# A change to a kernel

A Trainium2 kernel in raw Bass. Each change is traced through the code before it is run; then its result is given, and at the end why.

## The inputs

From the reference program:

~~~python
D_MODEL = 1024
BATCH = 1
SEQ = 128
DEPTH = 2
DEC_BATCH = 1
DEC_SEQ = 512
PAST_LEN = 128
GRID_W = 64
HEAD_DIM = 64
NA_HEADS = 4
NA_WIN_ROWS = 8
NA_WIN_COLS = 16
NA_QCOLS = 16
NA_KCOLS = 32
POOL_GROUPS = 4
POOL_GW = 64
POOL_WINDOWS = (2, 4, 8, 16)
MLA_HEADS = 4
MLA_Q_RANK = 256
MLA_KV_RANK = 128
MLA_NOPE = 64
MLA_ROPE = 32
MLA_V = 64
SWA_HEADS = 4
SWA_KV_HEADS = 2
SWA_WINDOW = 128
SWA_BLOCK = 128
D_FF = 4 * D_MODEL
Q_BLOCK = 128
ROPE_THETA = 10000.0
EPS = 1e-6
NEG = -1e30
IN_SIZES = (NA_HEADS * HEAD_DIM, NA_HEADS * HEAD_DIM, NA_HEADS * HEAD_DIM,
            POOL_GROUPS * POOL_GW,
            MLA_Q_RANK, MLA_KV_RANK, MLA_ROPE,
            SWA_HEADS * HEAD_DIM, SWA_KV_HEADS * HEAD_DIM, SWA_KV_HEADS * HEAD_DIM)
IN_COLS = sum(IN_SIZES)
MIX_WIDTH = NA_HEADS * HEAD_DIM + POOL_GROUPS * POOL_GW + MLA_HEADS * MLA_V + SWA_HEADS * HEAD_DIM
kernel_name = 'hybrid_dit_parallel_heads_step'
~~~

The reference program's inputs, by name, type and shape:

~~~text
x_prompt: float32 [1, 128, 1024]
x_sample: float32 [1, 512, 1024]
cache_na_k: float32 [1, 2, 128, 4, 64]
cache_na_v: float32 [1, 2, 128, 4, 64]
cache_mla_ckv: float32 [1, 2, 128, 128]
cache_mla_kpe: float32 [1, 2, 128, 32]
cache_swa_k: float32 [1, 2, 128, 2, 64]
cache_swa_v: float32 [1, 2, 128, 2, 64]
c: float32 [1, 1024]
c_ctx: float32 [1024]
norm1: float32 [2, 1024]
norm2: float32 [2, 1024]
w_ada: float32 [2, 1024, 6144]
b_ada: float32 [2, 6144]
w_in: float32 [2, 1024, 1952]
w_out: float32 [2, 1024, 1024]
na_q_norm: float32 [2, 64]
na_k_norm: float32 [2, 64]
na_rpb: float32 [2, 4, 15, 31]
pool_w: float32 [2, 4, 64, 64]
pool_scale: float32 [2, 256]
mla_q_a_norm: float32 [2, 256]
mla_w_uq: float32 [2, 256, 384]
mla_kv_norm: float32 [2, 128]
mla_w_ukv: float32 [2, 128, 512]
mla_q_norm: float32 [2, 96]
mla_k_norm: float32 [2, 96]
swa_q_norm: float32 [2, 64]
swa_k_norm: float32 [2, 64]
swa_sink: float32 [2, 4]
mlp_w1: float32 [2, 1024, 4096]
mlp_w2: float32 [2, 4096, 1024]
~~~

## The kernel

This version passes the check below. Parts that the changes do not touch are left out, as marked.

~~~python
from contextlib import ExitStack
import numpy as np
import concourse.bass as bass
from concourse import mybir
ALU = mybir.AluOpType
ACT = mybir.ActivationFunctionType
AX_X = mybir.AxisListType.X
F32 = mybir.dt.float32
F32R = mybir.dt.float32r
P = 128
D = 1024
KC = D // P
DEPTH = 2
CTX, LAT, PAST = 128, 512, 128
NTOK = CTX + LAT
NT = NTOK // P
# ... lines 17 to 19 left out
ROWS = LAT // GRID_W
HD = 64
D_FF = 4 * D
EPS = 1e-6
# ... lines 24 to 27 left out
EDGE = P + REACH
KV_RANK, Q_RANK, NOPE, ROPE, DV = 128, 256, 64, 32, 64
# ... lines 30 to 40 stand in the diff
ADA_GROUPS = (2, 0, 3, 1)
OWN, OVER_MIX, FIRST, ROOM = 2, 2, 6, 10
# ... lines 43 to 55 left out
def ada_before(u):
    return [v for v in range(u) if ada_place(v) == ada_place(u)]
# ... lines 58 to 64 stand in the diff
         "mla_q_norm": 96, "mla_k_norm": 96, "mla_kv_norm": 128, "swa_sink": 4}
GAIN_AT = dict(zip(GAINS, np.cumsum([0, *GAINS.values()])[:-1].tolist()))
NGAIN = sum(GAINS.values())
# ... lines 68 to 74 stand in the diff
            for j in range(2):
                out += [(l, "w1", g + 1, j)] * (g + 1 < GROUPS) + [(l, "w2", g, j)]
# ... lines 77 to 89 left out
def psum_steps():
    proj, trans, acc = [], [], []
    trans += [("x", c, "dve") for c in range(2)] + [("vec", l, "act") for l in range(DEPTH)]
# ... lines 93 to 99 stand in the diff
        trans += [(l, n, h, "act") for n in ("naq", "nak", "swq") for h in range(2)] + [(l, "swk", 0, "act")]
        acc += [(l, "win", c, "act") for c in range(2)] + [(l, "mix", c, "dve") for c in range(2)]
# ... lines 102 to 114 left out
        self.at = {s[:-1]: i for i, s in enumerate(steps)}
# ... lines 116 to 120 left out
        self.eng, self.own, self.count = eng, own, {}
    def __call__(self, ins, sem=None):
        sem = self.own if sem is None else sem
# ... lines 124 to 127 left out
def hybrid_kernel(nc, a, o):
    units = weight_units()
    proj, trans, acc = psum_steps()
    proj_at = {s: i for i, s in enumerate(proj)}
# ... lines 132 to 135 left out
        before = sum(2 if p[1] == "C" else 1 for p in pairs[:i])
# ... lines 137 to 139 left out
    def at(name, off, shape, dt=F32):
        size = int(np.prod(shape[1:]))
        assert off + size <= room, (name, off + size, room)
        return nc.alloc_sbuf_tensor_at(name, shape, dt, offset=base + 4 * off)
# ... lines 144 to 152 left out
    w_hi = sb("w_hi", [P, 2, WU], F32R)
    w_lo = sb("w_lo", [P, 2, WU], F32R)
# ... lines 155 to 162 left out
    gains = sb("gains", [P, NGAIN])
# ... lines 164 to 169 left out
    vcol = sb("vcol", [P, DEPTH, NVEC])
# ... lines 171 to 173 left out
    cexp = sb("cexp", [P, 16])
    hstat = sb("hstat", [P, 24])
# ... lines 176 to 183 left out
    A0 = top[0]
    x_in = at("x_in", A0, [P, NT, D])
    vec_in = at("vec_in", A0 + NT * D, [P, DEPTH, P])
# ... lines 187 to 211 left out
    c_v = at("c_v", A0 + 5632, [P, NT + 1, 256])
    T0 = A0 + 7168
    cq_st = at("cq_st", T0, [P, NT, Q_RANK])
    ckv_st = at("ckv_st", T0 + 8480, [P, NT, KV_RANK + ROPE])
    q_st = at("q_st", T0, [P, NT, 4 * QK])
    k_st = at("k_st", T0 + 2080, [P, NT + 1, 4, QK])
    cqT_hi = at("cqT_hi", T0 + 4384, [P, 2, NTOK], F32R)
# ... lines 219 to 231 stand in the diff
    a_k = at("a_k", A0 + 2560, [P, 2, NTOK + PAST])
    a_v = at("a_v", A0 + 4096, [P, NCB, 2, 256])
# ... lines 234 to 237 left out
    d_v = at("d_v", A0 + 11520, [P, NT + 1, P])
    T1 = A0 + 12288
# ... lines 240 to 246 stand in the diff
    pool_band = at("pool_band", T1 + 2560, [P, 4, 2, EDGE])
    H_HI, H_LO = KC * NTOK, 2 * KC * NTOK
# ... lines 249 to 255 stand in the diff
        ps = ctx.enter_context(nc.psum_tensor("ps", [P, 4096], F32))
        rpb_pad = nc.dram_tensor("rpb_pad", (DEPTH, 60, 64), F32).ap()
        nav_rows = nc.dram_tensor("nav_rows", (DEPTH, LAT, 256), F32).ap()
        def sem(name):
            return ctx.enter_context(nc.semaphore(name))
        x_in_dma, vec_dma, const_dma, gain_dma = sem("x_in_dma"), sem("vec_dma"), sem("const_dma"), sem("gain_dma")
        cache_dma, pool_w_dma = sem("cache_dma"), sem("pool_w_dma")
        w_dma = [sem("w_dma0"), sem("w_dma1")]
# ... lines 264 to 269 left out
        out_st0, out_st1, out_ckv = sem("out_st0"), sem("out_st1"), sem("out_ckv")
        out_y = sem("out_y")
        consts_set = sem("consts_set")
# ... lines 273 to 278 stand in the diff
        w_hi_ready, p_read, t_act, m_act = sem("w_hi_ready"), sem("p_read"), sem("t_act"), sem("m_act")
        cond_exp, ada_rows, sq_ready, sqrt_ready = sem("cond_exp"), sem("ada_rows"), sem("sq_ready"), sem("sqrt_ready")
        h_hi_ready, st_sq, st_sqrt, t_hi = sem("h_hi_ready"), sem("st_sq"), sem("st_sqrt"), sem("t_hi")
# ... lines 282 to 284 left out
        w_lo_ready, t_dve, m_dve, y_read = sem("w_lo_ready"), sem("t_dve"), sem("m_dve"), sem("y_read")
        cond_ready, ada_reduced, tok_ready = sem("cond_ready"), sem("ada_reduced"), sem("tok_ready")
# ... lines 287 to 289 left out
        h_lo_ready, st_mean, st_normed = sem("h_lo_ready"), sem("st_mean"), sem("st_normed")
# ... lines 291 to 297 left out
        def bank(b, n=512):
            return ps[:, 512 * b:512 * b + n]
# ... lines 300 to 304 left out
        def trans_view(i, width):
            b = 2 if i % 2 == 0 else 6
            if trans[i][0] == "out":
                b = 2 * (i % 2)
            return ps[:, 512 * b:512 * b + width]
# ... lines 310 to 324 left out
        def nav_tile(l, b, j):
# ... lines 326 to 332 stand in the diff
            return 1 if is_plain(n) else NBLK.get(units[n][1], 1)
        def splits(n, b=None):
            return sum(blocks_of(m) for m in range(n)) + (blocks_of(n) if b is None else b + 1)
# ... lines 336 to 384 left out
        def wait_unit_done(eng, n):
            u = units[n]
            l, kind = u[0], u[1]
            if kind in ("w1", "w2"):
                g, j = u[2], u[3]
                if kind == "w1":
                    eng.wait_ge(plain_done, 2 * PLAIN * l + 2 * j + 2)
                else:
                    eng.wait_ge(y_done, (l * GROUPS + g) * KC + 4 * j + 4)
            elif kind == "wo":
# ... lines 395 to 410 stand in the diff
                return k_st[:, :, :, :].rearrange("p t h w -> p (t h) w")
            b = {"naq": 0, "nak": 1, "nav": 0, "swq": 1, "swkv": 0}[n]
            if n == "swkv":
# ... lines 414 to 423 stand in the diff
                return sq_k[:, :].rearrange("p (g w) -> p g w", w=NOPE)
# ... lines 425 to 456 left out
        def wait_ada(eng, u):
            eng.wait_ge(ada_dma[ada_place(u)], 16 * (len(ada_before(u)) + 1))
# ... lines 459 to 465 stand in the diff
        ONE_BANK = [(("turn", k // 5), None) if k % 5 == 4 else (None, ("unit", k - k // 5)) for k in range(20)]
# ... lines 467 to 489 left out
        def build_table(do, eng, b, sem):
# ... lines 491 to 494 left out
            do(eng.tensor_tensor(a_table[b][:, :, :, :], bias, mask.broadcast_to([P, 4, 8, KCOLS]), ALU.add), sem)
# ... lines 496 to 503 stand in the diff
                if n >= 2:
                    sp.wait_ge(w_lo_ready, splits(n - 2))
                u = units[n]
                l, kind = u[0], u[1]
                dst = w_raw[:, n % 2, :]
                if kind == "up":
                    sp.dma_start(dst[:, 0:768].rearrange("p (k c) -> p k c", k=2),
                                 a["mla_w_uq"][l].rearrange("(k p) c -> p k c", p=P)).then_inc(w_dma[n % 2], 16)
                    sp.dma_start(dst[:, 768:1280], a["mla_w_ukv"][l]).then_inc(w_dma[n % 2], 16)
                    return
                if kind == "w2":
                    g, j = u[2], u[3]
                    src = a["mlp_w2"][l, 512 * g:512 * g + 512, 512 * j:512 * j + 512]
                    sp.dma_start(dst.rearrange("p (k c) -> p k c", k=GC),
                                 src.rearrange("(k p) c -> p k c", p=P)).then_inc(w_dma[n % 2], 16)
                    return
                if kind == "wo":
                    src = a["w_out"][l, :, UW * u[2]:UW * u[2] + UW]
                    dst = dst.rearrange("p (k c) -> p k c", k=KC)
                    sp.dma_start(dst[:, 0:6, :], src[0:768].rearrange("(k p) c -> p k c", p=P)).then_inc(w_dma[n % 2], 16)
                    for h in range(2):
                        r = 768 + P * h
# ... lines 526 to 531 stand in the diff
                else:
                    src = a["w_in"][l, :, COLS[kind]:COLS[kind] + unit_width(n) // KC]
                sp.dma_start(dst[:, 0:unit_width(n)].rearrange("p (k c) -> p k c", k=KC),
                             src.rearrange("(k p) c -> p k c", p=P)).then_inc(w_dma[n % 2], 16)
# ... lines 536 to 542 left out
            def load_adas(first, ks):
                for k in ks:
# ... lines 545 to 554 stand in the diff
            sp.wait_ge(t_done, trans_ix.at[("x", KC - 1)] + 1)
# ... lines 556 to 562 left out
            for l in range(DEPTH):
# ... lines 564 to 573 left out
                for name, w in GAINS.items():
                    sp.dma_start(gains[:, GAIN_AT[name]:GAIN_AT[name] + w],
                                 a[name][l].unsqueeze(0).broadcast_to([P, w])).then_inc(gain_dma, 16)
# ... lines 577 to 581 left out
                for g in range(4):
# ... lines 583 to 592 stand in the diff
                sp.dma_start(a_vx[:, 1, :], a["cache_na_v"][0, l].rearrange("t h d -> t (h d)")).then_inc(ad_cache_dma, 16)
                sp.dma_start(d_v[:, NT, :], a["cache_swa_v"][0, l].rearrange("t h d -> t (h d)")).then_inc(ad_cache_dma, 16)
                sp.wait_ge(rpb_dma, 32 * DEPTH)
                for r in range(ROWS):
                    src = bass.AP(rpb_pad.tensor, offset=(60 * l + 4 * r) * 64, ap=[[1, QC], [64, 32], [1, 48]])
# ... lines 598 to 679 left out
        def _(act):
            do = Linked(act, act_chain)
            def copy(out, in_, sem=None, scale=None):
                if scale is None:
                    do(nc.scalar.activation(out, in_, ACT.Copy), sem)
                else:
                    do(nc.scalar.activation(out, in_, ACT.Copy, scale=scale), sem)
            def split_hi(n):
                if n >= len(units):
                    return
                act.wait_ge(w_dma[n % 2], dma_count(n))
                if n >= 2:
                    wait_unit_done(act, n - 2)
                w = unit_width(n)
                copy(w_hi[:, n % 2, 0:w], w_raw[:, n % 2, 0:w], w_hi_ready)
# ... lines 695 to 709 left out
            def ada_ticks(first, ks):
                for k in ks:
                    ada_tick(first, k)
# ... lines 713 to 725 left out
            def first_norm(l):
                if l:
                    load_sqrt()
                    for c in range(KC):
                        act.wait_ge(y_read, (l * GROUPS - 1) * KC + c + 1)
# ... lines 731 to 736 stand in the diff
                    root_x(0)
# ... lines 738 to 740 left out
                    split_hi(0)
# ... lines 742 to 749 stand in the diff
                else:
                    parts = (("b11", 0, 0, CTX, 0), ("b11", 1, CTX, HALF, CTX), ("b12", 1, 0, HALF, HALF))
                for k, (name, m, s, e, at0) in enumerate(parts):
                    do(nc.scalar.activation(x_of("raw", name)[:, c // 2, s:e], xT[:, c, at0:at0 + e - s], ACT.Copy,
                                            scale=acol[:, c, m:m + 1]), x_scaled if k != 1 else None)
# ... lines 755 to 773 left out
            def evacuate(l, n, t, dst, src_cols):
                i = proj_at[(l, n, t)]
                act.wait_ge(p_done, i + 1)
# ... lines 777 to 793 stand in the diff
            def root(l, n):
                act.wait_ge(st_mean, norm_at(l, n) + 1)
                do(nc.scalar.activation(hstat[:, :], hstat[:, :], ACT.Sqrt), st_sqrt)
            def turn(l, n, part):
# ... lines 798 to 806 stand in the diff
                    copy(c_k[0:QK, part, :], trans_view(i, NTOK + PAST)[0:QK], t_act, scale=gcol[0:QK, 1:2])
                elif n == "naq":
                    v = trans_view(i, NTOK)
                    copy(a_q[:, part, 0:CTX], v[:, 0:CTX])
                    copy(a_q[:, part, CTX:NTOK].rearrange("p (b r c) -> p r b c", b=NCB, r=ROWS),
                         v[:, CTX:NTOK].rearrange("p (r b c) -> p r b c", r=ROWS, b=NCB), t_act)
                elif n == "swq":
                    v = trans_view(i, NTOK)
                    r = 64 * part
                    copy(d_q[r:r + 64, 0, :], v[0:64])
                    copy(d_q[r:r + 64, 1, :], v[64:128], t_act)
                elif n == "nak":
                    copy(a_k[:, part, :], trans_view(i, NTOK + PAST), t_act)
                else:
                    copy(d_k[:, :], trans_view(i, NTOK + PAST), t_act)
            def attention(l, kind_list, behind_exps={}):
# ... lines 823 to 855 left out
                for j in range(len(todo) + lag + 1):
# ... lines 857 to 866 left out
                    if kind_list == "AD" and j < len(todo):
# ... lines 868 to 873 stand in the diff
            for l in range(DEPTH):
# ... lines 875 to 881 stand in the diff
            for l in range(DEPTH):
                U = 45 * l
                late = 48 * l + 16
                first_norm(l)
                def unit(n, name, dst, cols, root_of=None, tiles=NT, split=True, first=0):
                    if split:
                        split_hi(U + n + 1)
                    for t in range(first, tiles):
# ... lines 890 to 917 stand in the diff
                def naq(first, tiles):
                    unit(3, "naq", lambda t: st[:, 0, t, :], 256, first=first, tiles=tiles, split=False)
# ... lines 920 to 1043 left out
        def _(dve):
            do = Linked(dve, dve_chain)
            V = nc.vector
            def f32(ap):
                return ap.bitcast(F32)
            def split_lo(n):
                if n >= len(units):
                    return
                dve.wait_ge(w_hi_ready, splits(n))
                w = unit_width(n)
                do(V.tensor_tensor(w_lo[:, n % 2, 0:w], w_raw[:, n % 2, 0:w], f32(w_hi[:, n % 2, 0:w]),
                                   ALU.subtract), w_lo_ready)
# ... lines 1056 to 1078 left out
            def ada_ticks(first, ks):
                for k in ks:
                    ada_tick(first, k)
# ... lines 1082 to 1136 left out
            def h_of(l):
# ... lines 1138 to 1147 left out
                for c in range(KC):
                    if c == 2:
                        ada_ticks(48 * l, turn_slice(l, 1))
# ... lines 1151 to 1156 stand in the diff
                        ada_ticks(48 * l, turn_slice(l, 3))
# ... lines 1158 to 1164 left out
                        lo(c - 2)
# ... lines 1166 to 1173 stand in the diff
                hs = hstat[:, 0:g]
                if n == "swkv":
                    hs = hs.rearrange("p (t h) -> p t h", h=2)
                do(V.tensor_reduce(hs, sq_of(n), AX_X, ALU.add))
                do(V.tensor_scalar(hstat[:, :], hstat[:, :], 1.0 / w, EPS, ALU.mult, ALU.add), st_mean)
                dve.wait_ge(st_sqrt, norm_at(l, n) + 1)
                do(V.reciprocal(hstat[:, :], hstat[:, :]))
                shape = list(x.shape)
                do(V.tensor_tensor(x, x, hs.unsqueeze(len(shape) - 1).broadcast_to(shape), ALU.mult))
# ... lines 1183 to 1189 stand in the diff
                if n == "swq":
# ... lines 1191 to 1209 left out
            def rope_tables():
                for tab, name in ((rope_q, "mla_q_norm"), (rope_k, "mla_k_norm")):
                    row = gain_row(name).broadcast_to([P, 4, ROPE])
                    do(V.tensor_tensor(tab[:, 0], rope_c[:, 0], row, ALU.mult))
# ... lines 1214 to 1222 stand in the diff
                do(V.tensor_tensor(k_rope[:, 0], kpe[:, 1:NT], rope_k[:, 0], ALU.mult))
# ... lines 1224 to 1245 left out
            def norm_q(l, beside_root):
# ... lines 1247 to 1253 stand in the diff
                x = st_of("q")
                do(V.tensor_tensor(x[:, :, NOPE:QK], q_rope[:, :, :, :].rearrange("p t h w -> p (t h) w"),
                                   hs.unsqueeze(2).broadcast_to([P, 20, ROPE]), ALU.mult))
                dve.wait_ge(out_ckv, 32 * (l + 1))
                do(V.tensor_tensor(x[:, :, 0:NOPE], x[:, :, 0:NOPE], hs.unsqueeze(2).broadcast_to([P, 20, NOPE]), ALU.mult),
                   st_normed)
            def norm_k(l):
                dve.wait_ge(st_sq, norm_at(l, "k") + 1)
# ... lines 1262 to 1265 left out
                dve.wait_ge(st_sqrt, norm_at(l, "k") + 1)
# ... lines 1267 to 1269 left out
            def turn(l, n, part):
# ... lines 1271 to 1281 stand in the diff
                def maximum_c(i, pair, h):
# ... lines 1283 to 1337 left out
            def add_gated(d, gate, b, sem):
# ... lines 1339 to 1342 left out
                do(V.scalar_tensor_tensor(x, lat_part, gate[:, 1:2], x, ALU.mult, ALU.add), sem)
# ... lines 1344 to 1349 left out
            dve.wait_ge(cond_exp, 1)
            dve.wait_ge(consts_set, 1)
# ... lines 1352 to 1358 stand in the diff
            do(V.memset(hstat[:, :], 1.0))
            for l in range(DEPTH):
# ... lines 1361 to 1365 left out
                invert(2 * l)
# ... lines 1367 to 1396 stand in the diff
                split_lo(U + 5)
# ... lines 1398 to 1562 left out
        def _(pe):
# ... lines 1564 to 1643 left out
            def ada_ticks(first, ks):
                for k in ks:
                    ada_tick(first, k)
# ... lines 1647 to 1668 left out
            def first_norm(l):
                wait_read(trans_ix, did["t"] - 1, t_act, t_dve)
                wait_read(trans_ix, did["t"] - 2, t_act, t_dve)
                if l:
# ... lines 1673 to 1676 left out
                    ada_ticks(48 * l, range(4, 7))
# ... lines 1678 to 1717 stand in the diff
                for t in tiles:
                    i = proj_at[(l, name, t)]
                    assert i == did["p"]
                    if i >= 2:
                        pe.wait_ge(p_read, i - 1)
                    tok = slice(P * t, P * t + P)
                    if name == "uq":
                        w = [x[:, s, 0:768].rearrange("p (k c) -> p k c", k=2) for x in (w_hi, w_lo)]
                        x, cols, kk = (cqT_hi[:, :, tok], cqT_lo[:, :, tok]), 4 * QK, 2
                    elif name == "ukv":
                        w = [x[:, s, 768:1280].rearrange("p (k c) -> p k c", k=1) for x in (w_hi, w_lo)]
                        x = [y[:, tok].unsqueeze(1) for y in (ckvT_hi, ckvT_lo)]
                        cols, kk = 512, 1
                    else:
                        w = [x[:, s, 0:unit_width(n)].rearrange("p (k c) -> p k c", k=KC) for x in (w_hi, w_lo)]
                        x, cols, kk = (h_hi[:, :, tok], h_lo[:, :, tok]), unit_width(n) // KC, KC
                    for k in range(kk) if half is None else range(4 * half, 4 * half + 4):
                        for q, (p, r) in enumerate(((0, 0), (1, 0), (0, 1))):
                            last = M.matmul(bank(proj_bank(i))[:, 0:cols], x[p][:, k, :], w[r][:, k, :],
                                            start=k == 0 and q == 0, stop=k == kk - 1 and q == 2)
                    if half == 0:
                        continue
                    last.then_inc(p_done, 1)
                    did["p"] += 1
# ... lines 1742 to 1780 left out
                def turn(i, pair):
                    pe.wait_ge(p_normed, i + 1)
                    if i > todo[0][0]:
                        pe.wait_ge(pt_ready, i)
                    for h in range(2):
                        for j in range(keys_of(pair[0], pair[1])):
                            c = 2048 + 512 * h + P * j if j < 4 else 3072 + P * h
                            last = M.transpose(ps[:, c:c + P], probs(i, pair)[:, h, P * j:P * j + P], ident[:, :])
                    last.then_inc(turned, 1)
# ... lines 1790 to 1822 left out
            def turn_result(c):
                pe.wait_ge(y_read, KC * (DEPTH * GROUPS - 1) + c + 1)
                transpose_step(("out", c), [(xT[:, c, P * t:P * t + P], P * t) for t in range(NT)])
            pe.wait_ge(consts_set, 1)
            pe.wait_ge(x_in_dma, 32)
# ... lines 1828 to 1834 stand in the diff
            for l in range(DEPTH):
                U = 45 * l
                if l:
# ... lines 1838 to 1863 stand in the diff
                    transpose_step((l, "k", h), [(k_st[:, t, h, :], P * t) for t in range(NT + 1)])
                pe.wait_ge(st_normed, norm_at(l, "q") + 1)
                q_head(0)
                q_head(1)
                project(l, U + 3, "naq", range(1))
                q_head(2)
                q_head(3)
                pe.wait_ge(st_normed, norm_at(l, "k") + 1)
                for h in range(4):
                    k_head(h)
                pe.wait_ge(ada_reduced, 12 * l + 8)
# ... lines 1875 to 2073 left out
        for half in range(2):
# ... lines 2075 to 2117 left out
~~~

## The check

Each version is built for the chip and then run in the instruction-level simulator with its race detector on. The run must end, and the outputs must be finite and agree with the reference within bounds. A version can fail by a data race, a semaphore race, a deadlock, NaN or inf, wrong values, a read of memory that it has not written, or a refusal by the build. The simulator fills memory that was never written with NaN and refuses most reads of bytes that still belong to an earlier tile.

## Change 1, to the kernel above

~~~diff
--- before.py
+++ after.py
@@ -30,11 +30,12 @@
 QK = NOPE + ROPE
 SCALE = HD ** -0.5
 SCALE_C = QK ** -0.5
-COLS = {"naq": 0, "nak": 256, "nav": 512, "pool": 768, "cq": 1024, "ckv": 1280, "swq": 1440, "swkv": 1696}
+COLS = {"naq": 0, "nak": 256, "nav": 512, "pool": 768, "cq": 1024, "swq": 1440, "swkv": 1696}
 KPE = 1408
 UW = 256
 WU = KC * UW
 CKV_W = 160
+MLA_W = 256 + CKV_W
 GROUPS = 8
 GC = D_FF // P // GROUPS
 AR, AC = 4, 256
@@ -58,7 +59,7 @@
 CQ_BANKS = (4, 5, 0, 6, 7)
 NCB, QC, KCOLS = 4, 16, 32
 KEY_START = [min(max(min(max(QC * b - 8, 0), GRID_W - 16), 0), GRID_W - KCOLS) for b in range(NCB)]
-R_ADA, R_N1, R_N2, R_PS, R_C, NVEC = 0, 48, 56, 64, 66, 82
+R_ADA, R_N1, R_N2, R_PS, R_C, R_QA, R_KV, NVEC = 0, 48, 56, 64, 66, 82, 84, 85
 SHIFT1, SCALE1, GATE1, SHIFT2, SCALE2, GATE2 = (8 * i for i in range(6))
 H_DVE = (0, 1, 4, 6)
 GAINS = {"na_q_norm": 64, "na_k_norm": 64, "swa_q_norm": 64, "swa_k_norm": 64, "mla_q_a_norm": 256,
@@ -68,7 +69,8 @@
 def weight_units():
     out = []
     for l in range(DEPTH):
-        out += [(l, n) for n in ("cq", "ckv", "up", "naq", "nak", "nav", "swq", "swkv", "pool")]
+        out += [(l, "cq", half) for half in range(2)]
+        out += [(l, n) for n in ("up", "naq", "nak", "nav", "swq", "swkv", "pool")]
         out += [(l, "wo", j) for j in range(D // UW)]
         out += [(l, "w1", 0, j) for j in range(2)]
         for g in range(GROUPS):
@@ -93,7 +95,7 @@
     trans += [("x", c, "dve") for c in range(2, KC)]
     for l in range(DEPTH):
         acc += [(l, "sum1", "dve")] * (l > 0) + [(l, "rstd", "act")]
-        for n in ("cq", "ckv", "uq", "ukv", "naq", "nak", "nav", "swq", "swkv", "pool"):
+        for n in ("cq", "uq", "ukv", "naq", "nak", "nav", "swq", "swkv", "pool"):
             proj += [(l, n, t) for t in range(NT + (n == "ukv"))]
         trans += [(l, "cq", 0, "dve"), (l, "cq", 1, "dve"), (l, "ckv", 0, "dve")]
         trans += [(l, n, h, "act") for n in ("q", "k") for h in range(4)]
@@ -219,13 +221,16 @@
     cqT_lo = at("cqT_lo", T0 + 5664, [P, 2, NTOK], F32R)
     ckvT_hi = at("ckvT_hi", T0 + 6944, [P, NTOK + PAST], F32R)
     ckvT_lo = at("ckvT_lo", T0 + 7712, [P, NTOK + PAST], F32R)
+    kv_out = at("kv_out", T0 + 9280, [P, KV_RANK])
     sq_cq = at("sq_cq", T0 + 2080, [P, NT, Q_RANK])
+    sq_ckv = at("sq_ckv", T0 + 3360, [P, NT, KV_RANK + ROPE])
     sq_up = at("sq_up", T0 + 4384, [P, NT * 4 * QK])
     sq_k = at("sq_k", T0 + 6304, [P, (NT + 1) * 4 * NOPE])
     R0 = A0 + 2560
     q_rope, q_rope_sin = at("q_rope", R0, [P, NT, 4, ROPE]), at("q_rope_sin", R0 + 640, [P, 4, 4, ROPE])
     rope_q, rope_k = at("rope_q", R0 + 1152, [P, 2, 4, ROPE]), at("rope_k", R0 + 1408, [P, 2, 4, ROPE])
     k_rope, kpe_stat = at("k_rope", R0 + 1664, [P, 2, 4, ROPE]), at("kpe_stat", R0 + 1920, [P, 8])
+    kv_scale, eps_q = at("kv_scale", R0 + 1928, [P, 8]), at("eps_q", R0 + 1936, [P, 8])
     pr_c = at("pr_c", T0, [P, 2, 2, NT * P])
     pt_c = at("pt_c", T0 + 2560, [P, 2, 2, NT * P])
     a_q = at("a_q", A0, [P, 2, NTOK])
@@ -240,7 +245,7 @@
     st = at("st", T1, [P, 2, NT, 256])
     sq_st = at("sq_st", T1 + 2560, [P, NT, 256])
     rope_tmp_q = at("rope_tmp_q", A0 + 8192, [P, 2, 4, 4, HD])
-    rope_tmp_k = [at("rope_tmp_k0", T1 + 3904, [P, 4, 2, HD]), at("rope_tmp_k1", A0 + 10752, [P, 4, 2, HD])]
+    rope_tmp_k = [at("rope_tmp_k0", T1 + 3896, [P, 4, 2, HD]), at("rope_tmp_k1", A0 + 10752, [P, 4, 2, HD])]
     pr_a = [at(f"pr_a{i}", off, [P, 2, 512]) for i, off in enumerate((T1, T1 + 1024, A0 + 1280))]
     pt_a = at("pt_a", T1 + 2048, [P, 2, 2, 512])
     pool_u = at("pool_u", A0 + 1280, [P, NT, 256])
@@ -249,7 +254,7 @@
     pool_d = [at("pool_d0", H_HI + 4 * NTOK, [P, NTOK]), at("pool_d1", H_HI + 5 * NTOK, [P, NTOK])]
     a_table = [at(f"a_table{i}", h + c * NTOK, [P, 4, 8, KCOLS])
                for i, (h, c) in enumerate(((H_LO, 6), (H_HI, 6), (H_LO, 4), (H_HI, 4)))]
-    ada_row = at("ada_row", A0 + 16704, [P, 512])
+    ada_row = at("ada_row", A0 + 16696, [P, 512])
     y_out = at("y_out", A0, [P, NT, D])
     ctx = ExitStack()
     with ctx:
@@ -273,6 +278,7 @@
         pool_chain = sem("pool_chain")
         dv_ready = sem("dv_ready")
         t_done, p_done, m_done, y_done = sem("t_done"), sem("p_done"), sem("m_done"), sem("y_done")
+        cq_half, ckv_read = sem("cq_half"), sem("ckv_read")
         ada_used, ada_turned = sem("ada_used"), sem("ada_turned")
         scored, turned, pv_done = sem("scored"), sem("turned"), sem("pv_done")
         act_chain = sem("act_chain")
@@ -326,7 +332,7 @@
             return bass.AP(nav_rows.tensor, offset=(l * LAT + 4 * j * GRID_W + KEY_START[b]) * 256,
                            ap=[[GRID_W * 256, 4], [256, 32], [1, 256]])
         def unit_width(n):
-            return {"up": 1280, "ckv": KC * CKV_W}.get(units[n][1], WU)
+            return {"up": 1280, "cq": KC // 2 * MLA_W}.get(units[n][1], WU)
         def is_plain(n):
             return units[n][1] == "w1" and units[n][2] == 0
         def blocks_of(n):
@@ -395,16 +401,14 @@
                 eng.wait_ge(m_done, acc_ix.at[(l, "wo", 2 * u[2] + 1)] + 1)
             elif kind == "up":
                 eng.wait_ge(p_done, proj_at[(l, "ukv", NT)] + 1)
+            elif kind == "cq" and u[2] == 0:
+                eng.wait_ge(cq_half, l + 1)
             else:
                 eng.wait_ge(p_done, proj_at[(l, kind, NT - 1)] + 1)
-        NORMS = ("cq", "ckv", "q", "k", "naq", "nak", "swq", "swkv")
+        NORMS = ("ckv", "q", "k", "naq", "nak", "swq", "swkv")
         def norm_at(l, n):
             return l * len(NORMS) + NORMS.index(n)
         def st_of(n):
-            if n == "cq":
-                return cq_st[:, :, :]
-            if n == "ckv":
-                return ckv_st[:, :, 0:KV_RANK]
             if n == "q":
                 return q_st[:, :, :].rearrange("p t (h w) -> p (t h) w", w=QK)
             if n == "k":
@@ -414,10 +418,6 @@
                 return st[:, b, :, 0:128].rearrange("p t (h w) -> p t h w", w=HD)
             return st[:, b, :, :].rearrange("p t (h w) -> p (t h) w", w=HD)
         def sq_of(n):
-            if n == "cq":
-                return sq_cq[:, :, :]
-            if n == "ckv":
-                return sq_cq[:, :, 0:KV_RANK]
             if n == "q":
                 return sq_up[:, :].rearrange("p (g w) -> p g w", w=QK)
             if n == "k":
@@ -459,7 +459,7 @@
         IN_ATTENTION, EARLY = 20, 2
         LAG = {"C": 2, "AD": 3}
         def late_ticks(l, stage):
-            cuts = (0, 0, 4, 8, 14, 18)
+            cuts = (0, 0, 2, 4, 6, 10, 18)
             return range(cuts[stage], cuts[stage + 1])
         TWO_BANKS = [(("turn", (k - 5) // 4) if k >= 5 and k % 4 == 1 else None, ("unit", k) if k < 16 else None)
                      for k in range(18)]
@@ -496,8 +496,6 @@
         block = ctx.enter_context(nc.Block())
         @block.sync
         def _(sp):
-            def row(ap, n):
-                return ap.rearrange("(r c) -> r c", r=n)
             def load_weights(n):
                 if n >= len(units):
                     return
@@ -526,6 +524,12 @@
                         sp.dma_start(dst[HD * h:HD * h + HD, 6:8, :], src[r:r + P].rearrange("(k p) c -> p k c", p=HD))\
                           .then_inc(w_dma[n % 2], 16)
                     return
+                if kind == "cq":
+                    k = D // 2 * u[2]
+                    src = a["w_in"][l, k:k + D // 2, COLS["cq"]:COLS["cq"] + MLA_W]
+                    sp.dma_start(dst[:, 0:unit_width(n)].rearrange("p (k c) -> p k c", k=KC // 2),
+                                 src.rearrange("(k p) c -> p k c", p=P)).then_inc(w_dma[n % 2], 16)
+                    return
                 if kind == "w1":
                     c = 512 * u[2] + UW * u[3]
                     src = a["mlp_w1"][l, :, c:c + UW]
@@ -545,10 +549,6 @@
                     load_ada(first + k)
             sp.dma_start(x_in[:, 0, :], a["x_prompt"][0]).then_inc(x_in_dma, 16)
             sp.dma_start(x_in[:, 1:NT, :], a["x_sample"][0].rearrange("(t p) d -> p t d", p=P)).then_inc(x_in_dma, 16)
-            for l in range(DEPTH):
-                for r, src, n in ((R_ADA, a["b_ada"][l], 48), (R_N1, a["norm1"][l], 8), (R_N2, a["norm2"][l], 8),
-                                  (R_PS, a["pool_scale"][l], 2), (R_C, a["c_ctx"], 8), (R_C + 8, a["c"][0], 8)):
-                    sp.dma_start(vec_in[r:r + n, l, :], row(src, n)).then_inc(vec_dma, 16)
             load_adas(0, range(8))
             load_weights(0)
             load_adas(0, range(8, AFTER_X))
@@ -583,10 +583,11 @@
                     q = 64 * (g % 2)
                     sp.dma_start(pool_w[q:q + 64, g // 2, q:q + 64], a["pool_w"][l, g]).then_inc(pool_w_dma, 16)
                 load_weights(U + 2)
-                load_adas(48 * l + 16, range(8))
+                load_adas(48 * l + 16, range(6))
                 load_weights(U + 3)
+                load_adas(48 * l + 16, range(6, 12))
                 load_weights(U + 4)
-                load_adas(48 * l + 16, range(8, 16))
+                load_adas(48 * l + 16, range(12, 16))
                 for n in (5, 6):
                     load_weights(U + n)
                 sp.wait_ge(pv_done, pair_at[(l, "C", 3, 1)] + 1)
@@ -731,6 +732,7 @@
                         square_x(2 * l, c)
                     ada_ticks(48 * l, range(5))
                     root_x(2 * l)
+                    split_hi(45 * l + 1)
                     take_rstd(l)
                     ada_ticks(48 * l, range(5, 10))
                 else:
@@ -742,8 +744,11 @@
                 h_halves(2 * l, range(1))
                 ada_ticks(48 * l, range(10, 15))
                 h_halves(2 * l, range(1, 4))
+                if l == 0:
+                    split_hi(1)
                 ada_ticks(48 * l, range(15, 20))
                 h_halves(2 * l, range(4, KC))
+                split_hi(45 * l + 2)
             def scale_halves(l, c):
                 if c % 2:
                     parts = (("b22", 1, 0, HALF, HALF), ("b21", 0, 0, CTX, 0), ("b21", 1, CTX, HALF, CTX))
@@ -777,17 +782,21 @@
                 src = bank(proj_bank(i))
                 if n == "ukv":
                     v = src.rearrange("p (h c) -> p h c", h=4)
-                    copy(k_st[:, t, :, 0:NOPE], v[:, :, 0:NOPE])
-                    copy(c_v[:, t, :].rearrange("p (h d) -> p h d", h=4), v[:, :, NOPE:NOPE + DV], p_read)
+                    s = kv_scale[:, t:t + 1] if t < NT else None
+                    copy(k_st[:, t, :, 0:NOPE], v[:, :, 0:NOPE], scale=s)
+                    copy(c_v[:, t, :].rearrange("p (h d) -> p h d", h=4), v[:, :, NOPE:NOPE + DV], p_read, scale=s)
                 else:
                     copy(dst, src[:, 0:src_cols], p_read)
             def square(l, n):
                 i = norm_at(l, n)
                 if i and n != "k":
                     act.wait_ge(st_mean, i)
+                if n == "ckv":
+                    act.wait_ge(ckv_read, NT * (l + 1))
+                    do(nc.scalar.activation(sq_ckv[:, :, :], ckv_st[:, :, :], ACT.Square))
+                    do(nc.scalar.activation(sq_cq[:, :, :], cq_st[:, :, :], ACT.Square), st_sq)
+                    return
                 out, x = sq_of(n), st_of(n)
-                if n == "ckv":
-                    out, x = sq_cq[:, :, 0:KV_RANK + ROPE], ckv_st[:, :, :]
                 if n == "k":
                     x = k_st[:, :, :, 0:NOPE].rearrange("p t h w -> p (t h) w")
                 do(nc.scalar.activation(out, x, ACT.Square), st_sq)
@@ -798,9 +807,11 @@
                 i = trans_ix.at[(l, n, part)]
                 act.wait_ge(t_done, i + 1)
                 if n == "cq":
-                    copy(cqT_hi[:, part, :], trans_view(i, NTOK), t_hi)
+                    copy(cqT_hi[:, part, :], trans_view(i, NTOK), t_hi, scale=vcol[:, l, R_QA + part:R_QA + part + 1])
                 elif n == "ckv":
-                    copy(ckvT_hi[:, :], trans_view(i, NTOK + PAST), t_hi)
+                    v = trans_view(i, NTOK + PAST)
+                    copy(ckvT_hi[:, 0:NTOK], v[:, 0:NTOK], scale=vcol[:, l, R_KV:R_KV + 1])
+                    copy(ckvT_hi[:, NTOK:NTOK + PAST], v[:, NTOK:NTOK + PAST], t_hi)
                 elif n == "q":
                     copy(c_q[0:QK, part, :], trans_view(i, NTOK)[0:QK], t_act, scale=gcol[0:QK, 0:1])
                 elif n == "k":
@@ -868,6 +879,13 @@
                         exps(*todo[j])
             def square_tokens(t):
                 do(nc.scalar.activation(x_sq[:, :], x_in[:, t, :], ACT.Square, accum_out=tok_rstd[:, t:t + 1]), x_squared)
+            def row(ap, n):
+                return ap.rearrange("(r c) -> r c", r=n)
+            for l in range(DEPTH):
+                for r, src, n in ((R_ADA, a["b_ada"][l], 48), (R_N1, a["norm1"][l], 8), (R_N2, a["norm2"][l], 8),
+                                  (R_PS, a["pool_scale"][l], 2), (R_C, a["c_ctx"], 8), (R_C + 8, a["c"][0], 8),
+                                  (R_QA, a["mla_q_a_norm"][l], 2), (R_KV, a["mla_kv_norm"][l], 1)):
+                    act.dma_start(vec_in[r:r + n, l, :], row(src, n)).then_inc(vec_dma, 16)
             act.wait_ge(x_in_dma, 32)
             square_tokens(0)
             square_tokens(1)
@@ -875,7 +893,7 @@
                 i = trans_ix.at[("vec", l)]
                 act.wait_ge(t_done, i + 1)
                 copy(vcol[:, l, :], trans_view(i, NVEC), t_act)
-            do(nc.scalar.activation(cexp[:, :], vcol[:, 0, R_C:NVEC], ACT.Exp, scale=-1.0), cond_exp)
+            do(nc.scalar.activation(cexp[:, :], vcol[:, 0, R_C:R_C + 16], ACT.Exp, scale=-1.0), cond_exp)
             for t in range(2, NT):
                 square_tokens(t)
             load_sqrt()
@@ -890,28 +908,27 @@
                         evacuate(l, name, t, dst(t), cols)
                         if t == 1 and root_of:
                             root(l, root_of)
-                unit(0, "cq", lambda t: cq_st[:, t, :], 256)
-                square(l, "cq")
+                unit(0, "cq", lambda t: cq_st[:, t, :], 256, split=False)
                 ada_ticks(late, late_ticks(l, 1))
-                unit(1, "ckv", lambda t: ckv_st[:, t, :], 160, "cq")
-                square(l, "ckv")
                 turn(l, "cq", 0)
                 turn(l, "cq", 1)
-                split_hi(U + 3)
+                ada_ticks(late, late_ticks(l, 2))
+                turn(l, "ckv", 0)
+                square(l, "ckv")
+                ada_ticks(late, late_ticks(l, 3))
+                unit(2, "uq", lambda t: q_st[:, t, :], 4 * QK, tiles=2, split=False)
                 root(l, "ckv")
-                ada_ticks(late, late_ticks(l, 2))
-                unit(2, "uq", lambda t: q_st[:, t, :], 4 * QK, tiles=3, split=False)
+                unit(2, "uq", lambda t: q_st[:, t, :], 4 * QK, first=2, split=False)
+                square(l, "q")
+                ada_ticks(late, late_ticks(l, 4))
                 act.wait_ge(st_normed, norm_at(l, "ckv") + 1)
-                act.dma_start(o["mla_ckv_new"][0, l], ckv_st[:, 0, 0:KV_RANK]).then_inc(out_ckv, 16)
+                unit(2, "ukv", lambda t: None, 0, None, NT + 1, split=False)
+                act.dma_start(o["mla_ckv_new"][0, l], kv_out[:, :]).then_inc(out_ckv, 16)
                 act.dma_start(o["mla_kpe_new"][0, l], ckv_st[:, 0, KV_RANK:KV_RANK + ROPE]).then_inc(out_ckv, 16)
-                turn(l, "ckv", 0)
-                unit(2, "uq", lambda t: q_st[:, t, :], 4 * QK, first=3, split=False)
-                unit(2, "ukv", lambda t: None, 0, None, NT + 1, split=False)
-                square(l, "q")
-                ada_ticks(late, late_ticks(l, 3))
                 square(l, "k")
                 root(l, "q")
-                ada_ticks(late, late_ticks(l, 4))
+                split_hi(U + 3)
+                ada_ticks(late, late_ticks(l, 5))
                 split_hi(U + 4)
                 act.wait_ge(gcol_dma, 32 * (l + 1))
                 act.wait_ge(rpb_dma, 32 * DEPTH)
@@ -1151,6 +1168,8 @@
                         if l == 0:
                             split_lo(0)
                     if c == 4:
+                        if l == 0:
+                            split_lo(1)
                         ada_ticks(48 * l, turn_slice(l, 2))
                         scales(nrm, 4, 4)
                     if c == 6:
@@ -1166,8 +1185,7 @@
                 lo(KC - 2)
                 lo(KC - 1)
             def norm(l, n):
-                gain, w, g = {"cq": ("mla_q_a_norm", 256, 5), "ckv": ("mla_kv_norm", 128, 5),
-                              "naq": ("na_q_norm", HD, 20), "nak": ("na_k_norm", HD, 20),
+                gain, w, g = {"naq": ("na_q_norm", HD, 20), "nak": ("na_k_norm", HD, 20),
                               "swq": ("swa_q_norm", HD, 20), "swkv": ("swa_k_norm", HD, 10)}[n]
                 x = st_of(n)
                 dve.wait_ge(st_sq, norm_at(l, n) + 1)
@@ -1183,7 +1201,7 @@
                 row = gains[:, GAIN_AT[gain]:GAIN_AT[gain] + w]
                 for _ in shape[1:-1]:
                     row = row.unsqueeze(1)
-                last = n in ("cq", "ckv", "naq", "nak")
+                last = n in ("naq", "nak")
                 do(V.tensor_tensor(x, x, row.broadcast_to(shape), ALU.mult), st_normed if last else None)
                 if last:
                     return
@@ -1214,9 +1232,24 @@
                     for s in range(2):
                         do(V.tensor_tensor(turned_halves(tab[:, 1], s), turned_halves(rope_c[:, 1], s),
                                            turned_halves(row, 1 - s), ALU.mult))
+            def norm_latents(l):
+                dve.wait_ge(st_sq, norm_at(l, "ckv") + 1)
+                do(V.tensor_reduce(hstat[:, 0:NT], sq_ckv[:, :, 0:KV_RANK], AX_X, ALU.add))
+                do(V.tensor_scalar(hstat[:, :], hstat[:, :], 1.0 / KV_RANK, EPS, ALU.mult, ALU.add), st_mean)
+                do(V.tensor_reduce(kpe_stat[:, 0:NT], sq_ckv[:, :, KV_RANK:KV_RANK + ROPE], AX_X, ALU.add))
+                do(V.tensor_reduce(eps_q[:, 0:NT], sq_cq[:, :, :], AX_X, ALU.add))
+                do(V.tensor_scalar(eps_q[:, 0:NT], eps_q[:, 0:NT], EPS / Q_RANK, EPS * EPS, ALU.mult, ALU.add))
+                dve.wait_ge(st_sqrt, norm_at(l, "ckv") + 1)
+                do(V.reciprocal(kv_scale[:, 0:NT], hstat[:, 0:NT]))
+                row = gains[:, GAIN_AT["mla_kv_norm"]:GAIN_AT["mla_kv_norm"] + KV_RANK]
+                do(V.scalar_tensor_tensor(kv_out[:, :], ckv_st[:, 0, 0:KV_RANK], kv_scale[:, 0:1], row, ALU.mult, ALU.mult),
+                   st_normed)
+            def take_ckv(l):
+                for t in range(NT):
+                    dve.wait_ge(p_read, proj_at[(l, "cq", t)] + 1)
+                    do(V.tensor_copy(ckv_st[:, t, :], bank(CQ_BANKS[t])[:, UW:MLA_W]), ckv_read)
             def rope_of_k():
                 kpe, old = ckv_st[:, :, KV_RANK:KV_RANK + ROPE], cache_in[:, 128:160].unsqueeze(1)
-                do(V.tensor_reduce(kpe_stat[:, 0:NT], sq_cq[:, :, KV_RANK:KV_RANK + ROPE], AX_X, ALU.add))
                 do(V.tensor_tensor(k_rope[:, 0, 0:1, :], old, old, ALU.mult))
                 do(V.tensor_reduce(kpe_stat[:, NT:NT + 1], k_rope[:, 0, 0:1, :], AX_X, ALU.add))
                 do(V.tensor_scalar(kpe_stat[:, 0:NT + 1], kpe_stat[:, 0:NT + 1], 1.0 / QK, EPS, ALU.mult, ALU.add))
@@ -1247,7 +1280,9 @@
                 dve.wait_ge(st_sq, norm_at(l, "q") + 1)
                 hs = hstat[:, 0:20]
                 do(V.tensor_reduce(hs, sq_of("q"), AX_X, ALU.add))
-                do(V.tensor_scalar(hstat[:, :], hstat[:, :], 1.0 / QK, EPS, ALU.mult, ALU.add), st_mean)
+                each = hs.rearrange("p (t h) -> p t h", h=4)
+                do(V.scalar_tensor_tensor(each, each, 1.0 / QK, eps_q[:, 0:NT].unsqueeze(2).broadcast_to([P, NT, 4]),
+                                          ALU.mult, ALU.add), st_mean)
                 beside_root()
                 dve.wait_ge(st_sqrt, norm_at(l, "q") + 1)
                 do(V.reciprocal(hstat[:, :], hstat[:, :]))
@@ -1271,11 +1306,14 @@
                 i = trans_ix.at[(l, n, part)]
                 dve.wait_ge(t_hi, 3 * l + {"cq": 0, "ckv": 2}[n] + part + 1)
                 if n == "cq":
-                    do(V.tensor_tensor(cqT_lo[:, part, :], trans_view(i, NTOK), f32(cqT_hi[:, part, :]),
-                                       ALU.subtract), t_dve)
+                    do(V.scalar_tensor_tensor(cqT_lo[:, part, :], trans_view(i, NTOK), vcol[:, l, R_QA + part:R_QA + part + 1],
+                                              f32(cqT_hi[:, part, :]), ALU.mult, ALU.subtract), t_dve)
                 else:
-                    do(V.tensor_tensor(ckvT_lo[:, :], trans_view(i, NTOK + PAST), f32(ckvT_hi[:, :]),
-                                       ALU.subtract), t_dve)
+                    v = trans_view(i, NTOK + PAST)
+                    do(V.scalar_tensor_tensor(ckvT_lo[:, 0:NTOK], v[:, 0:NTOK], vcol[:, l, R_KV:R_KV + 1],
+                                              f32(ckvT_hi[:, 0:NTOK]), ALU.mult, ALU.subtract))
+                    do(V.tensor_tensor(ckvT_lo[:, NTOK:NTOK + PAST], v[:, NTOK:NTOK + PAST],
+                                       f32(ckvT_hi[:, NTOK:NTOK + PAST]), ALU.subtract), t_dve)
             def attention(l, kind_list):
                 lag = LAG[kind_list]
                 todo = [(pair_at[(l, *p)], p) for kind in kind_list for p in attention_pairs(kind)]
@@ -1352,7 +1390,7 @@
             do(V.tensor_scalar(cexp[:, :], cexp[:, :], 1.0, None, ALU.add))
             do(V.reciprocal(cexp[:, :], cexp[:, :]))
             do(V.tensor_tensor(cond[:, :, 0:2].rearrange("p k m -> p m k"),
-                               vcol[:, 0, R_C:NVEC].rearrange("p (m k) -> p m k", m=2),
+                               vcol[:, 0, R_C:R_C + 16].rearrange("p (m k) -> p m k", m=2),
                                cexp[:, :].rearrange("p (m k) -> p m k", m=2), ALU.mult), cond_ready)
             for c in range(4, KC):
                 take_x(c)
@@ -1367,30 +1405,32 @@
                 if l == 0:
                     ada_ticks(0, range(5))
                     scales(0, 0, 4)
+                else:
+                    split_lo(U + 1)
                 late = 48 * l + 16
                 h_of(l)
+                split_lo(U + 2)
+                take_ckv(l)
                 dve.wait_ge(const_dma, 64)
                 dve.wait_ge(gain_dma, 16 * len(GAINS) * (l + 1))
                 dve.wait_ge(cache_dma, 64 * (l + 1))
-                split_lo(U + 1)
-                split_lo(U + 2)
                 ada_ticks(late, late_ticks(l, 1))
-                norm(l, "cq")
                 rope_tables()
                 turn(l, "cq", 0)
                 turn(l, "cq", 1)
-                norm(l, "ckv")
                 ada_ticks(late, late_ticks(l, 2))
+                turn(l, "ckv", 0)
+                ada_ticks(late, late_ticks(l, 3))
+                norm_latents(l)
                 rope_of_k()
-                turn(l, "ckv", 0)
                 place_rope_of_k()
                 rope_of_q(l, 0, 3)
                 rope_of_q(l, 3, NT)
+                norm_q(l, lambda: ada_ticks(late, late_ticks(l, 4)))
                 split_lo(U + 3)
-                ada_ticks(late, late_ticks(l, 3)[0:2])
-                norm_q(l, lambda: ada_ticks(late, late_ticks(l, 3)[2:]))
+                ada_ticks(late, late_ticks(l, 5)[0:4])
                 norm_k(l)
-                ada_ticks(late, late_ticks(l, 4))
+                ada_ticks(late, late_ticks(l, 5)[4:])
                 split_lo(U + 4)
                 attention(l, "C")
                 norm(l, "naq")
@@ -1678,40 +1718,43 @@
                     pe.wait_ge(y_read, did["y"])
                     spread_rstd(l)
                     ada_ticks(48 * l, range(7, 16))
-                    project_cq(l, 45 * l, range(1))
+                    project_cq(l, range(1))
                     ada_ticks(48 * l, range(16, 19))
-                    project_cq(l, 45 * l, range(1, 2))
+                    project_cq(l, range(1, 2))
                     ada_ticks(48 * l, range(19, 20))
-                    project_cq(l, 45 * l, range(2, KC))
+                    project_cq(l, range(2, KC))
                 else:
                     ada_ticks(0, range(4))
                     spread_rstd(0)
                     ada_ticks(0, range(4, 15))
-                    project_cq(0, 0, range(2))
+                    project_cq(0, range(1))
                     ada_ticks(0, range(15, 19))
-                    project_cq(0, 0, range(2, 3))
+                    project_cq(0, range(1, 2))
                     ada_ticks(0, range(19, 20))
-                    project_cq(0, 0, range(3, KC))
-            def project_cq(l, n, ks):
-                s = n % 2
-                pe.wait_ge(w_lo_ready, splits(n))
-                w = [x[:, s, :].rearrange("p (k c) -> p k c", k=KC) for x in (w_hi, w_lo)]
+                    project_cq(0, range(2, KC))
+            def project_cq(l, ks):
                 if ks[0] == 0:
                     if did["p"]:
                         pe.wait_ge(p_read, did["p"])
                     wait_read(acc_ix, acc_ix.at[(l, "rstd")], m_act, m_dve)
                     if l:
                         wait_read(acc_ix, acc_ix.at[(l, "sum1")], m_act, m_dve)
+                half = KC // 2
                 for k in ks:
+                    n = 45 * l + k // half
+                    pe.wait_ge(w_lo_ready, splits(n))
+                    w = [x[:, n % 2, 0:half * MLA_W].rearrange("p (k c) -> p k c", k=half) for x in (w_hi, w_lo)]
                     pe.wait_ge(h_lo_ready, l * KC + k + 1)
                     for t in range(NT):
                         tok = slice(P * t, P * t + P)
                         for q, (x, r) in enumerate(((h_hi, 0), (h_lo, 0), (h_hi, 1))):
-                            last = M.matmul(bank(CQ_BANKS[t])[:, 0:UW], x[:, k, tok], w[r][:, k, :],
+                            last = M.matmul(bank(CQ_BANKS[t])[:, 0:MLA_W], x[:, k, tok], w[r][:, k % half, :],
                                             start=k == 0 and q == 0, stop=k == KC - 1 and q == 2)
                         if k == KC - 1:
                             last.then_inc(p_done, 1)
                             did["p"] += 1
+                    if k == half - 1:
+                        last.then_inc(cq_half, 1)
             def project(l, n, name, tiles=range(NT), half=None):
                 s = n % 2
                 pe.wait_ge(w_lo_ready, splits(n))
@@ -1828,7 +1871,7 @@
             for c in range(KC):
                 transpose_step(("x", c), [(x_in[:, t, P * c:P * c + P], P * t) for t in range(NT)])
                 if c == 1:
-                    pe.wait_ge(vec_dma, 16 * 6 * DEPTH)
+                    pe.wait_ge(vec_dma, 16 * 8 * DEPTH)
                     for l in range(DEPTH):
                         transpose_step(("vec", l), [(vec_in[0:NVEC, l, :], 0)])
             pe.wait_ge(cond_ready, 1)
@@ -1838,26 +1881,25 @@
                     pe.wait_ge(u_read, 6 * SEVEN * l)
                 first_norm(l)
                 late = 48 * l + 16
-                project(l, U + 1, "ckv", range(1))
-                pe.wait_ge(p_read, proj_at[(l, "cq", NT - 1)] + 1)
+                pe.wait_ge(p_read, proj_at[(l, "cq", 1)] + 1)
+                pe.wait_ge(ckv_read, NT * l + 2)
                 pe.wait_ge(ada_reduced, 12 * l + 4)
                 ada_ticks(late, late_ticks(l, 1))
-                project(l, U + 1, "ckv", range(1, NT))
-                pe.wait_ge(st_normed, norm_at(l, "cq") + 1)
+                pe.wait_ge(p_read, proj_at[(l, "cq", NT - 1)] + 1)
+                pe.wait_ge(ckv_read, NT * (l + 1))
                 for c in range(2):
                     transpose_step((l, "cq", c), [(cq_st[:, t, P * c:P * c + P], P * t) for t in range(NT)])
                 ada_ticks(late, late_ticks(l, 2))
-                pe.wait_ge(t_dve, KC + 3 * l + 2)
-                project(l, U + 2, "uq", range(3))
-                pe.wait_ge(st_normed, norm_at(l, "ckv") + 1)
                 pe.wait_ge(cache_dma, 64 * (l + 1))
                 transpose_step((l, "ckv", 0), [(ckv_st[:, t, 0:P], P * t) for t in range(NT)]
                                + [(cache_in[:, 0:P], NTOK)])
-                project(l, U + 2, "uq", range(3, NT))
+                ada_ticks(late, late_ticks(l, 3))
+                pe.wait_ge(t_dve, KC + 3 * l + 2)
+                project(l, U + 2, "uq")
+                ada_ticks(late, late_ticks(l, 4))
                 pe.wait_ge(t_dve, KC + 3 * l + 3)
                 project(l, U + 2, "ukv", range(NT + 1))
-                ada_ticks(late, late_ticks(l, 3))
-                ada_ticks(late, late_ticks(l, 4))
+                ada_ticks(late, late_ticks(l, 5))
                 def q_head(h):
                     transpose_step((l, "q", h), [(q_st[:, t, QK * h:QK * h + QK], P * t) for t in range(NT)])
                 def k_head(h):
~~~

### Trace

**Step 1. Hunks in order.**
- COLS loses "ckv"; `MLA_W` = 416. Vector rows R_QA = 82, R_KV = 84, NVEC = 85.
- Units "cq"/"ckv" become `(l,"cq",0)`, `(l,"cq",1)`; the "ckv" projection goes.
- New buffers `kv_out`, `sq_ckv`, `kv_scale`, `eps_q`; `rope_tmp_k0` and `ada_row` move down 8 words.
- New semaphores `cq_half`, `ckv_read`; NORMS drops "cq"; late cuts become (0,0,2,4,6,10,18).
- SP: a load for "cq"; vector DMAs move to ACT; ada loads regrouped.
- ACT: splits move into `first_norm`; gains become transpose scales; `kv_scale` scales ukv; units, squares and DMAs reorder.
- DVE: `take_ckv`, `norm_latents`, `eps_q` in `norm_q`, scaled lo parts, new order.
- PE: `project_cq` with 416 columns, `vec_dma` 256, new order.

**Step 2. Space.** `vcol` was 2·82·4 = 656 bytes and is now 680, 24 more. The fixed-address tail ends 8 words (32 bytes) lower, at A0+16696+512 = A0+17208. `base` and `room` are left out; the shift covers 24 bytes, and also 656→680 rounded to 32-byte units (672→704). `rope_tmp_k0` spans A0+16184..16696 and touches `ada_row` without overlap; `sq_st` ends at A0+16128.

`kv_out` is A0+16448..16576, directly behind `ckv_st` (T0+8480+800 = T0+9280). It shares bytes with `rope_tmp_k0`, examined in step 8. `sq_ckv` is T0+3360..4160, after `sq_cq` and inside `k_st` (T0+2080..4384).

**Step 3. Are vector rows and counts right?** Each layer issues 8 DMAs, so 16·8·2 = 256 matches `16 * 8 * DEPTH`, the total of all increments. `row(...,2)` gives rows 82 and 83 and the KV gain gives row 84; all 85 rows are written before the transpose of `vec_in[0:NVEC]`. The condition slice is now `R_C:R_C + 16`, still 16 columns. Whether SP's removed `row` has another use lies in lines left out.

**Step 4. Weights for cq.** Width is 4·416 = 1664, within 2048. Columns 1024..1439 hold cq, ckv and kpe. Two units replace two, so U = 45·l holds. For k = 0 n = 45l, for k = 3 still 45l, for k = 4 and 7 n = 45l+1 with `k % half` 0 and 3. The output of 416 fp32 fits one bank, and each bank has one group with `start` only at k = 0, q = 0. The Trainium skill's PSUM page makes that start clear the whole bank's bits, harmless with one group per bank.

Slot reuse: `split_hi(U+2)` waits on `cq_half >= l+1`, incremented by the last matmul of k = 3; the TensorE page has matmuls complete in program order. `split_hi(U+3)` waits p_done for cq tile 4.

**Step 5. Can the early splits deadlock?** Layer 0: ACT does ticks 10..14, `h_halves(1..3)`, then `split_hi(1)`. DVE at c == 4 blocks in `split_lo(1)` before `turn_slice(l, 2)`. Does ACT need that slice first? By the pattern of ONE_BANK, tick 14 is turn 2 and ticks 10..13 are units. If `turn_slice` follows groups of five (left out), DVE did turn 1, at tick 9, at c == 2. PE runs ticks 4..14 before `project_cq(range(1))`. `split_hi(1)` has n < 2, so it waits only its DMA. No printed line closes a cycle.

`split_hi(2)` needs k = 3, hence h_lo of 4 chunks and `split_lo(0)`; unit 1 is not needed before k = 4. PE's ticks 15..19 fall before k = 2. Layer 1: `split_hi(46)` waits y_done 64, all issued before PE enters that layer; DVE's `split_lo(46)` follows it. SP's load of U+1 is left out; U+2 waits `splits(U)`, U+3 `splits(U+1)`, U+4 `splits(U+2)`, all early.

**Step 6. PSUM sharing of the cq banks.** ACT reads columns 0..255 and increments p_read; DVE waits `proj_at[(l,"cq",t)] + 1` for that tile before reading the same bank, so the two engines do not meet. PE starts late ticks after p_read for cq 1 and `ckv_read` NT·l+2, which frees banks 4 and 5. Are those the late ticks' banks? The acc bank map is left out, but late ticks run beside transposes in 2, 3, 6, 7 and projections. Before transposes (banks 6, 7) and uq, PE waits all five of both counts: p_read 5 and ckv_read 5 in layer 0, ckv_read 10 in layer 1.

**Step 7. Squares and statistics.** ACT's `square(l,"ckv")` waits `ckv_read` 5(l+1), so `ckv_st` is written. `q_st` overlays `cq_st`; its uq writes follow that square on ACT and the cq transposes through p_done. `sq_ckv` and `sq_cq` are overwritten by `k_st`: DVE's `place_rope_of_k` comes after the reduces, and ACT's ukv copies wait `st_normed` of ckv, which ends `norm_latents`.

Counts: NORMS has 7 entries. ckv raises st_sq, st_mean, st_sqrt, st_normed to 7l+1; square q waits st_mean 7l+1; norm_q raises 7l+2. `sq_up` overlays cqT, but ACT has already waited for uq tile 4's p_done. `sq_k` overlays ckvT, after ukv tile NT.

hstat: layer 0 has memset 1.0, so columns 5..23 are positive under Sqrt; norm_q writes 20 columns and leaves the others finite.

**Step 8. New buffers' readers.** `kv_scale` columns 0..4 are written before `st_normed`; evacuation reads t < 5 and passes None for the cache tile. `eps_q` is read in norm_q. Both lie at A0+4488..4504, over layer 0's `x_in`: take_ckv's wait on p_read places DVE after ACT's `square_tokens` and PE's x transposes. Later `c_k` use follows st_normed of k.

`kv_out` is read by ACT's DMA after st_normed. DVE's `wait_ge(out_ckv, 32 * (l + 1))` counts both DMAs in full before norm_q ends, hence before `rope_tmp_k0`. ACT's `sq_st`, over `ckv_st`, waits st_mean of k, later still.

**Step 9. Arithmetic.** Let c be unnormalised and r² = 1/(ms(c)+EPS). Then q·r/√(r²·ms(q)+EPS) = q/√(ms(q)+EPS·ms(c)+EPS²). `EPS / Q_RANK` times the sum plus `EPS * EPS` is that term. k and v scale by kv_scale per token row; the gain enters per transposed partition, and the lo part subtracts hi from the same product. The cache columns stay unscaled. Each new DVE operation has at most one PSUM tensor input, as the PSUM page requires.

**Step 10. Late order.** DVE ticks 0..1, cq turns, 2..3, ckv turn, 4..5, then norm_latents; PE and ACT hold the same tick order. Ticks 6..9 sit between uq and ukv on PE, before ukv on ACT, and beside the root on DVE after st_mean. ACT reaches root q after ukv and the DMAs; none needs norm_q's end. Then split 3, ticks 10..13 on DVE, norm_k, 14..17. If ACT's root k comes after tick 17, PE's ticks to 17 need DVE only through 13. No cycle appears.

**Step 11. Forecast.** No printed line yields a fault. The riskiest access is `kv_out`, over `rope_tmp_k0`, closed by the `out_ckv` wait; the remaining doubt is SP's and ada ticks' unseen order. A pass is expected.

Verdict before the run: it passes the check (chance of passing: 82 in 100).

### Result

The version failed with a data race.

~~~text
PsumBankConflict: PSUM bank conflict (core 0): PE WRITE(ps) and the earlier DVE READ(ps) both use PSUM bank 4, partitions 0-31, and nothing orders them: the earlier instruction is DVE instruction #106 and engine PE is only synchronized with DVE instructions through #105.
Prior Instruction I-5296 : DVE TensorReduce wait:S[ada_turned]>=7 out=[dt.float32@mod_67_set+48:[[192, 128], [1, 8]]] in=[dt.float32@ps_set+2048:[[4096, 128], [128, 4], [1, 2], [32, 4]]] op=AluOpType.add axis=AxisListType.X  update:S[ada_reduced]++1
Current Instruction I-10755 :  PE Matmult wait:S[p_read]>=15 out=[dt.float32@ps_set+2048:[[4096, 128], [1, 256]]] in=[dt.float32r@w_hi_53_set+2048:[[4096, 128], [1, 256]], dt.float32r@h_hi_50_set:[[5120, 128], [1, 128]]] start_tensor_calc=True stop_tensor_calc=False tile_size=(128, 128) tile_position=(0, 0) 
~~~

## Trying a fix

PE's matmul, which waits `p_read` >= 15, is projection 16: in layer 0 cq takes 0 to 4, uq 5 to 9, ukv 10 to 15, so it is naq tile 0, in bank 4. The DVE reduce behind `ada_turned` >= 7 is late turn 2, tick 13 of `TWO_BANKS`. The old cuts put tick 13 inside `norm_q`, so `st_normed` covered it. With `cuts = (0, 0, 2, 4, 6, 10, 18)` DVE runs it in `late_ticks(l, 5)[0:4]`, after both `norm_q` and `split_lo(U + 3)`, PE's last DVE waits there. PE needs the seventh reduce of the layer. Waiting for 12 * l + 8 might deadlock, since tick 17 follows `norm_k`, whose root likely comes behind naq tile 0 on ACT. Turn 3 likely uses bank 5 and keeps its later wait.

~~~diff
--- before.py
+++ after.py
@@ -1908,4 +1908,5 @@
                 q_head(0)
                 q_head(1)
+                pe.wait_ge(ada_reduced, 12 * l + 7)
                 project(l, U + 3, "naq", range(1))
                 q_head(2)
~~~

The reduce of tick 13 raises `ada_reduced` to 12l+7, so the wait orders it before naq tile 0 in both layers. No cycle: PE has issued all late ticks, ACT runs them before its head turns, and DVE reaches tick 13 before `norm_k`. The eighth increment follows the seven counted ones in DVE order. What remains is that turn 3's bank is inferred, and the first race may have hidden a fault in left-out code; a pass is more likely. Chance of passing: 77 in 100.

The patched version passed the check.

The run confirms that waiting for the seventh reduction orders it before naq tile 0 and that the added wait closes no cycle in the simulator; the patched version was not run on a chip. The patch cures the fault and keeps the change's order of work; PE now holds that projection, and what it issues after it, until the reduction is done. Running `late_ticks(l, 5)[0:4]` before `split_lo(U + 3)` on DVE should order the pair too, through the projection's wait for `w_lo_ready`; that was not run. Turn 3's bank and the deadlock risk of 12 * l + 8 were guesses at left-out lines.

## Why change 1 failed

The deciding rule, from the Trainium skill's page on PSUM: two engines that touch one bank and quadrant must be ordered, whatever bytes they touch. Before the change, `late_ticks(l, 3)[2:]` ran inside `norm_q`, so `st_normed` of q came after the reduction. A chip could be harmed: that page measures `PSUM_COLLISION` and wrong reads when such accesses overlap, and an early overwrite also spoils the sum.

The trace in hindsight. Step 10 went wrong. It placed ticks "10..13 on DVE" after split 3 and closed with "No cycle appears", testing only for deadlock. It did not ask which wait stood between tick 13's reduction and the next projection. Its remark that "PE's ticks to 17 need DVE only through 13" is no more than an upper bound: had those ticks waited for tick 13's reduction, the naq matmul would have been ordered after it, and the message shows that PE had no such wait. Step 11 then forecast a pass and named `kv_out` as the riskiest access, which was not where the fault lay. Step 6 noted that late ticks run beside "transposes in 2, 3, 6, 7 and projections", but followed bank sharing only as far as uq.

The printed lines were enough to raise the question: `TWO_BANKS` puts a turn at tick 13, the change moves that tick behind `norm_q`, and PE's printed waits up to the first matmul of `project(l, U + 3, "naq", range(1))` name nothing later on DVE than `split_lo(U + 3)`. The bank number itself came from the message.

A smaller slip is in step 7: `sq_k`, T0+6304 to T0+7840, covers part of `cqT_lo`, all of `ckvT_hi` and part of `ckvT_lo`, not just "ckvT". Waiting for the last ukv projection still covers all three.

To carry over. When a change moves PSUM reads past a semaphore increment on their engine, list the accesses by other engines to the same bank and quadrant that relied on that increment for order, and check that each is still ordered after the moved reads.
